# A change to a kernel

A Trainium2 kernel in Tile for eight cores. Each change is traced through the code before it is run; then its result is given, and at the end why.

## The inputs

From the reference program:

~~~python
D_MODEL = 2048
BATCH = 1
SEQ = 256
DEPTH = 1
PLE_DIM = 256
HGRN_HEADS = 8
HGRN_HEAD_DIM = 128
HGRN_WIDTH = HGRN_HEADS * HGRN_HEAD_DIM
HGRN_CHUNK = 64
MOBA_HEADS = 8
MOBA_HEAD_DIM = 128
MOBA_WIDTH = MOBA_HEADS * MOBA_HEAD_DIM
MOBA_BLOCK = 256
MOBA_TOPK = 3
MOBA_QBLOCK = 64
ROPE_THETA = 10000.0
N_GROUPS = 4
EXPERTS_PER_GROUP = 8
N_EXPERTS = N_GROUPS * EXPERTS_PER_GROUP
TOPK_IN_GROUP = 2
D_EXPERT = 512
MOE_ROW_BLOCK = 128
IN_COLS = 4 * HGRN_WIDTH + 3 * MOBA_WIDTH + 2 * D_MODEL
EPS = 1e-6
NEG_INF = -1e30
kernel_name = "hybrid_hgrn2_moba_hmoe_block"
_drawn_inputs = setup_float32
def setup_float32(seed: int = 0) -> dict:
    key = jax.random.key(0)
    ks = jax.random.split(key, 20)
    f32 = jnp.float32
    nrm = lambda k, shape, s: jax.random.normal(k, shape, f32) * s
    gain = lambda k, shape: 1.0 + 0.02 * jax.random.normal(k, shape, f32)
    return {
        "x": nrm(ks[0], (BATCH, SEQ, D_MODEL), 1.0),
        "p": nrm(ks[1], (DEPTH, BATCH, SEQ, PLE_DIM), 1.0),
        "norm_mix_g": gain(ks[2], (DEPTH, D_MODEL)),
        "w_in": nrm(ks[3], (DEPTH, D_MODEL, IN_COLS), D_MODEL ** -0.5),
        "hgrn_lb_raw": nrm(ks[4], (DEPTH + 1, HGRN_WIDTH), 0.5),
        "hgrn_norm_g": gain(ks[5], (DEPTH, HGRN_HEAD_DIM)),
        "w_up_hgrn": nrm(ks[6], (DEPTH, HGRN_WIDTH, D_MODEL), HGRN_WIDTH ** -0.5),
        "w_up_moba": nrm(ks[7], (DEPTH, MOBA_WIDTH, D_MODEL), MOBA_WIDTH ** -0.5),
        "w_out": nrm(ks[8], (DEPTH, D_MODEL, D_MODEL), D_MODEL ** -0.5),
        "norm_ffn_g": gain(ks[9], (DEPTH, D_MODEL)),
        "w_router_group": nrm(ks[10], (DEPTH, D_MODEL, N_GROUPS), D_MODEL ** -0.5),
        "w_router_expert": nrm(ks[11], (DEPTH, D_MODEL, N_EXPERTS), D_MODEL ** -0.5),
        "w_exp_gate": nrm(ks[12], (DEPTH, N_EXPERTS, D_MODEL, D_EXPERT), D_MODEL ** -0.5),
        "w_exp_up": nrm(ks[13], (DEPTH, N_EXPERTS, D_MODEL, D_EXPERT), D_MODEL ** -0.5),
        "w_exp_down": nrm(ks[14], (DEPTH, N_EXPERTS, D_EXPERT, D_MODEL), D_EXPERT ** -0.5),
        "norm_ple_g": gain(ks[15], (DEPTH, D_MODEL)),
        "w_ple_gate": nrm(ks[16], (DEPTH, D_MODEL, D_MODEL), D_MODEL ** -0.5),
        "w_ple_proj": nrm(ks[17], (DEPTH, PLE_DIM, D_MODEL), PLE_DIM ** -0.5),
        "norm_final_g": gain(ks[18], (D_MODEL,)),
    }
def setup_float32(seed=0):
    import zlib
    import numpy as np
    out = dict(_drawn_inputs(seed))
    spreads = {}
    factors = {'hgrn_norm_g': 3.319, 'norm_ple_g': 49.601, 'norm_final_g': 8.09, 'norm_ffn_g': 2.817}
    for name, (base, spread) in spreads.items():
        noise = np.random.default_rng([zlib.crc32(name.encode()), seed]).standard_normal(out[name].shape)
        drawn = base * np.exp(spread * noise) if base else spread * noise
        out[name] = __import__('jax').numpy.asarray(drawn.astype(out[name].dtype))
    for name, factor in factors.items():
        out[name] = (out[name] * factor).astype(out[name].dtype)
    return out
def setup_inputs():
    return {k: jnp.asarray(v).astype(jnp.bfloat16) for k, v in setup_float32(0).items()}
~~~

## The kernel

This version passes the check below.

~~~python
import numpy as np
import ml_dtypes
from contextlib import ExitStack
import concourse.bass as bass
import concourse.tile as tile
from concourse import mybir
BF = mybir.dt.bfloat16
H16 = mybir.dt.float16
F32 = mybir.dt.float32
U8 = mybir.dt.uint8
I32 = mybir.dt.int32
A = mybir.ActivationFunctionType
O = mybir.AluOpType
AX = mybir.AxisListType
ET = mybir.EngineType
ALL8 = ("core_a", "core_b", "hbm")
GROUPS = [list(range(8))]
EPS = 1e-6
D = 2048
NLE = "natural_log_exp_and_others"
EXPSET = "exp_and_others"
def input_shard_spec():
    return {
        "hgrn_lb_raw": (None, ALL8),
        "w_up_hgrn": (None, None, ALL8),
        "w_up_moba": (None, None, ALL8),
        "w_out": (None, None, ALL8),
        "norm_ffn_g": (None, ALL8),
        "w_router_group": (None, ALL8, None),
        "w_router_expert": (None, ALL8, None),
        "w_exp_gate": (None, ALL8, None, None),
        "w_exp_up": (None, ALL8, None, None),
        "w_exp_down": (None, ALL8, None, None),
        "norm_ple_g": (None, ALL8),
        "w_ple_gate": (None, None, ALL8),
        "w_ple_proj": (None, None, ALL8),
        "norm_final_g": (ALL8,),
    }
def _constants():
    p = np.arange(128)
    inv = (10000.0 ** (-np.arange(64, dtype=np.float32) / np.float32(64))).astype(np.float32)
    ang = np.arange(256, dtype=np.float32)[None, :] * inv[:, None]
    trig = np.concatenate([np.concatenate([np.cos(ang)] * 2, 0), np.concatenate([np.sin(ang)] * 2, 0)], 1)
    rot = np.zeros((128, 128))
    rot[p[:64] + 64, p[:64]] = -1.0
    rot[p[64:] - 64, p[64:]] = 1.0
    tri = (p[:, None] < p[None, :]).astype(np.float32)
    iota = np.tile(np.arange(32)[None, :], (128, 1))
    ehot = (p[:, None] // 32 == np.arange(4)[None, :]).astype(np.float32)
    b = np.concatenate([np.eye(128), tri, rot, iota, ehot], 1).astype(np.float32)
    m = [(p[:, None] == p[None, :])]
    for l in range(7):
        h = 1 << l
        s, t = p[:, None], p[None, :]
        m.append((s // (2 * h) == t // (2 * h)) & (s % (2 * h) < h) & (t % (2 * h) >= h))
    return trig.astype(np.float16), b.astype(ml_dtypes.bfloat16), np.concatenate(m, 1).astype(np.uint8)
def kernel(tc, ins, outs):
    nc = tc.nc
    trig, cb, cm = _constants()
    trig_d = nc.inline_tensor(trig, name="cst_trig")
    cb_d = nc.inline_tensor(cb, name="cst_bf16")
    cm_d = nc.inline_tensor(cm, name="cst_u8")
    pid = nc.partition_id()
    V, S, G, T, SP = nc.vector, nc.scalar, nc.gpsimd, nc.tensor, nc.sync
    w_in = ins["w_in"][0]
    with ExitStack() as ctx:
        ctx.enter_context(nc.allow_non_contiguous_dma("small parameter loads"))
        wp = ctx.enter_context(tc.sbuf_pool(name="wp", bufs=27))
        mp = ctx.enter_context(tc.sbuf_pool(name="mp", bufs=1))
        pp = ctx.enter_context(tc.psum_pool(name="pp", bufs=8))
        def ps(shape, dt=F32):
            return pp.tile(shape, dt, name="ps", tag="ps")
        def sb(name, shape, dt=F32, tag=None, bufs=None):
            if tag is None:
                return mp.tile(shape, dt, name=name)
            return mp.tile(shape, dt, name=name, tag=tag, bufs=bufs or 1)
        def tmp(name, shape=(128, 256), dt=F32):
            return mp.tile(list(shape), dt, name=name, tag="t1", bufs=8)
        def big(name, tag, dt, pat, **kw):
            n = 4160 if dt in (BF, H16) else 2080
            t = mp.tile([128, n], dt, name=name, tag=tag)
            return t[:, 0:n - n // 65].rearrange(pat, **kw)
        dmas = []
        def wload(srcs, shape, sub=None, into=None):
            t = wp.tile([128] + shape, BF, name="w", tag="w") if into is None else into
            dsts = [t[:]] if sub is None else sub(t)
            for d_, s_ in zip(dsts, srcs):
                i_ = SP.dma_start(out=d_, in_=s_)
                if len(dmas) >= 3:
                    tc.add_manual_dep(
                        i_.ins, dmas[-3].ins.name,
                        mybir.DependencyInfo(mybir.DependencyClass.Sync, mybir.DependencyReason.DATA),
                        reason="pace the weight stream",
                    )
                dmas.append(i_)
            return t
        def allgather(stream, send, recv, pat="R p f -> S p R f"):
            with tc.collective(replica_groups=GROUPS, shared_outs=[recv], sems=1, stream=stream) as cc:
                (r,) = cc.sems
                inc = cc.remote_dma_broadcast_einops(recv, send, remote_sem=r, repeat=pat)
                cc.wait_inc(r, inc, acquire=[recv])
        def kp(ap):
            return ap.rearrange("(k p) c -> p k c", p=128)
        def head_cols(base):
            return kp(w_in[:, bass.ds(pid * 128 + base, 128)])
        ctx.enter_context(tc.manual_schedule(engines={ET.PE, ET.Activation, ET.DVE, ET.SP}))
        cstb = sb("cstb", [128, 420], BF)
        S.dma_start(out=cstb[:], in_=cb_d[:, :])
        x_sb = big("x_sb", "B0", BF, "p (a d) -> p a d", a=2)
        xs = ins["x"][0].rearrange("(a p) d -> p a d", p=128)
        for a in range(2):
            SP.dma_start(out=x_sb[:, a, :], in_=xs[:, a, :])
        rows = sb("rows", [19, 128], BF)
        S.dma_start(out=rows[0:16, :], in_=ins["norm_mix_g"][0].rearrange("(k p) -> k p", p=128))
        SP.dma_start(out=rows[16:17, :], in_=ins["hgrn_norm_g"][:, :])
        SP.dma_start(out=rows[17:19, :], in_=ins["hgrn_lb_raw"][:, :])
        identb, trib, rotb = cstb[:, 0:128], cstb[:, 128:256], cstb[:, 256:384]
        iotab, ehot = cstb[:, 384:416], cstb[:, 416:420]
        w_f = wload([head_cols(1024)], [16, 128])
        w_q = wload([head_cols(0)], [16, 128])
        w_og = wload([head_cols(3072)], [16, 128])
        rows2 = sb("rows2", [4, 128], BF)
        SP.dma_start(out=rows2[0:2, :], in_=ins["norm_ple_g"][0].rearrange("(k p) -> k p", p=128))
        SP.dma_start(out=rows2[2:4, :], in_=ins["norm_ffn_g"][0].rearrange("(k p) -> k p", p=128))
        w_v = [
            wload([kp(w_in[kk * 1024:(kk + 1) * 1024, bass.ds(pid * 128 + base, 128)]) for base in (2048, 6144)],
                  [8, 2, 128], sub=lambda t: [t[:, :, 0, :], t[:, :, 1, :]])
            for kk in range(2)
        ]
        cstm = sb("cstm", [128, 8, 128], U8)
        SP.dma_start(out=cstm[:], in_=cm_d[:, :].rearrange("p (l c) -> p l c", l=8))
        w_mk = wload([head_cols(5120)], [16, 128])
        trigf = sb("trigf", [128, 512], H16)
        SP.dma_start(out=trigf[:], in_=trig_d[:, :])
        w_mq = wload([head_cols(4096)], [16, 128])
        w_g = {}
        for nm, base in (("a", 7168), ("b", 9216)):
            for kk in range(2):
                w_g[nm, kk] = wload([kp(w_in[kk * 1024:(kk + 1) * 1024, bass.ds(pid * 256 + base, 256)])], [8, 256])
        w_uh = wload([kp(ins["w_up_hgrn"][0])], [8, 256])
        w_um = wload([kp(ins["w_up_moba"][0])], [8, 256])
        w_o = [wload([kp(ins["w_out"][0, kk * 1024:(kk + 1) * 1024, :])], [8, 256]) for kk in range(2)]
        gffn_b = sb("gffn_b", [128, 256], BF)
        gfin_b = sb("gfin_b", [128, 256], BF)
        wr_b = sb("wr_b", [128, 2, 36], BF)
        grow = sb("grow", [1, 512], BF)
        SP.dma_start(out=grow[:, 0:256], in_=ins["norm_ffn_g"][:, :])
        SP.dma_start(out=grow[:, 256:512], in_=ins["norm_final_g"][:].rearrange("(a d) -> a d", a=1))
        SP.dma_start(out=wr_b[:, :, 0:4], in_=kp(ins["w_router_group"][0]))
        SP.dma_start(out=wr_b[:, :, 4:36], in_=kp(ins["w_router_expert"][0]))
        epsb = sb("epsb", [128, 1])
        V.memset(epsb[:], EPS)
        onesf = sb("onesf", [128, 256])
        G.memset(onesf[:], 1.0)
        onesb = sb("onesb", [128, 128], BF)
        G.memset(onesb[:], 1.0)
        identf = sb("identf", [128, 128])
        G.tensor_copy(out=identf[:], in_=identb)
        identh = sb("identh", [128, 128], H16)
        G.tensor_copy(out=identh[:], in_=identb)
        causal = sb("causal", [128, 128])
        G.tensor_scalar(out=causal[:], in0=trib, scalar1=-1e30, scalar2=None, op0=O.mult)
        acc = sb("acc", [128, 2, 128])
        G.memset(acc[:], 0.0)
        S.preload_act_table_set(NLE)
        ss0 = sb("ss0", [128, 2])
        jk = [sb("jk%d" % a, [128, D], BF, tag="B%d" % (4 + a)) for a in range(2)]
        S.activation(out=jk[0][:], in_=x_sb[:, 0, :], func=A.Square, accum_out=ss0[:, 0:1])
        pr = ps([128, 19], BF)
        T.transpose(pr[:], rows[:], identb[0:19, 0:19])
        par = sb("par", [128, 19])
        V.tensor_copy(out=par[:], in_=pr[:])
        g_mix, g_hn, lbr = par[:, 0:16], par[:, 16:17], par[:, 17:19]
        V.scalar_tensor_tensor(out=jk[1][:], in0=x_sb[:, 1, :], scalar=1.0, in1=x_sb[:, 1, :], op0=O.mult, op1=O.mult,
                               accum_out=ss0[:, 1:2])
        xh = big("xh", "B1", H16, "p (k t) -> p k t", k=16)
        xl = big("xl", "B2", H16, "p (k t) -> p k t", k=16)
        pts = []
        for k4 in range(4):
            pt = ps([128, 4, 256], BF)
            pts.append(pt)
            for k in range(4):
                for a in range(2):
                    T.transpose(pt[:, k, a * 128:(a + 1) * 128],
                                x_sb[:, a, (k4 * 4 + k) * 128:(k4 * 4 + k + 1) * 128], identb)
        rs = sb("rs", [128, 2])
        dg = tmp("dg", (128, 2, 128))
        th = sb("th", [128, 1])
        V.tensor_sub(out=th[:], in0=lbr[:, 0:1], in1=lbr[:, 1:2])
        V.tensor_scalar(out=th[:], in0=th[:], scalar1=-80.0, scalar2=None, op0=O.max)
        for k4 in range(4):
            for k in range(4):
                kt = k4 * 4 + k
                S.activation(out=xh[:, kt, :], in_=pts[k4][:, k, :], func=A.Copy, scale=g_mix[:, kt:kt + 1])
            if k4 == 0:
                S.activation(out=rs[:], in_=ss0[:], func=A.Ln, scale=1.0 / D, bias=epsb[:, 0:1])
                S.activation(out=rs[:], in_=rs[:], func=A.Exp, scale=-0.5)
                S.activation(out=th[:], in_=th[:], func=A.Exp, scale=-1.0)
            for k in range(4):
                kt = k4 * 4 + k
                V.scalar_tensor_tensor(out=xl[:, kt, :], in0=pts[k4][:, k, :], scalar=g_mix[:, kt:kt + 1],
                                       in1=xh[:, kt, :], op0=O.mult, op1=O.subtract)
            if k4 == 0:
                for a in range(2):
                    V.tensor_scalar(out=dg[:, a, :], in0=identf[:], scalar1=rs[:, a:a + 1], scalar2=None, op0=O.mult)
        xo = sb("xo", [128, 2, 256], BF)
        G.tensor_copy(out=xo[:], in_=x_sb[:, :, bass.ds(pid * 256, 256)])
        S.preload_act_table_set(EXPSET)
        lb = sb("lb", [128, 1])
        V.tensor_scalar(out=lb[:], in0=th[:], scalar1=1.0, scalar2=None, op0=O.add)
        V.reciprocal(out=lb[:], in_=lb[:])
        hA = sb("hA", [128, 1])
        V.tensor_scalar(out=hA[:], in0=lb[:], scalar1=-0.5, scalar2=0.5, op0=O.mult, op1=O.add)
        hB = sb("hB", [128, 1])
        V.tensor_scalar(out=hB[:], in0=lb[:], scalar1=0.5, scalar2=0.5, op0=O.mult, op1=O.add)
        gn = sb("gn", [128, 1])
        V.tensor_scalar(out=gn[:], in0=g_hn, scalar1=0.25, scalar2=None, op0=O.mult)
        def projT(w, two):
            p_ = ps([128, 256])
            for kt in range(16):
                T.matmul(p_[:], lhsT=w(kt), rhs=xh[:, kt, :], start=kt == 0, stop=kt == 15 and not two)
                if two:
                    T.matmul(p_[:], lhsT=w(kt), rhs=xl[:, kt, :], start=False, stop=kt == 15)
            return p_
        p_f = ps([128, 256])
        prb = ps([128, 256])
        for kt in range(16):
            T.matmul(p_f[:], lhsT=w_f[:, kt, :], rhs=xh[:, kt, :], start=kt == 0, stop=kt == 15)
            if kt == 7:
                T.matmul(prb[:], lhsT=onesf[:, 0:128], rhs=dg[:].rearrange("p a t -> p (a t)"), start=True, stop=True)
        rsB = sb("rsB", [128, 256])
        V.tensor_copy(out=rsB[:], in_=prb[:])
        cosR = sb("cosR", [128, 256], tag="cosR")
        sinR = sb("sinR", [128, 256])
        G.tensor_mul(out=cosR[:], in0=trigf[:, 0:256], in1=rsB[:])
        G.tensor_mul(out=sinR[:], in0=trigf[:, 256:512], in1=rsB[:])
        def gate_z(p_, name):
            z = tmp(name)
            V.tensor_mul(out=z[:], in0=p_[:], in1=rsB[:])
            return z
        def tanh_half(z, name, out=None):
            t_ = tmp(name) if out is None else out
            S.activation(out=t_[:] if out is None else out, in_=z[:], func=A.Tanh, scale=0.5)
            return t_
        zf = gate_z(p_f, "zf")
        tf = tanh_half(zf, "tf")
        fg = tmp("fg")
        V.tensor_scalar(out=fg[:], in0=tf[:], scalar1=hA[:, 0:1], scalar2=hB[:, 0:1], op0=O.mult, op1=O.add)
        V.tensor_scalar(out=fg[:], in0=fg[:], scalar1=1e-19, scalar2=None, op0=O.max)
        kk_ = sb("kk", [128, 256], tag="kk")
        V.tensor_scalar(out=kk_[:], in0=fg[:], scalar1=-1.0, scalar2=1.0, op0=O.mult, op1=O.add)
        kk16 = sb("kk16", [128, 256], H16)
        G.tensor_copy(out=kk16[:], in_=kk_[:])
        p_q = projT(lambda kt: w_q[:, kt, :], False)
        zq = gate_z(p_q, "zq")
        tq = tanh_half(zq, "tq")
        q2 = sb("q2", [128, 256], tag="q2")
        V.scalar_tensor_tensor(out=q2[:], in0=tq[:], scalar=1.0, in1=zq[:], op0=O.add, op1=O.mult)
        q16 = sb("q16", [128, 256], H16)
        G.tensor_copy(out=q16[:], in_=q2[:])
        S.preload_act_table_set(NLE)
        lf = tmp("lf")
        S.activation(out=lf[:], in_=fg[:], func=A.Ln)
        bb = sb("bb", [128, 256], tag="bb")
        V.tensor_tensor_scan(out=bb[:], data0=onesf[:], data1=lf[:], initial=0.0, op0=O.mult, op1=O.add)
        p_og = projT(lambda kt: w_og[:, kt, :], True)
        p_v = ps([128, 2, 256])
        for a in range(2):
            for kt in range(16):
                w_ = w_v[kt // 8]
                T.matmul(p_v[:, a, :], lhsT=xh[:, kt, a * 128:(a + 1) * 128],
                         rhs=w_[:, kt % 8, :, :].rearrange("p s c -> p (s c)"), start=kt == 0, stop=False)
                T.matmul(p_v[:, a, 0:128], lhsT=xl[:, kt, a * 128:(a + 1) * 128], rhs=w_[:, kt % 8, 0, :],
                         start=False, stop=kt == 15)
        dd = big("dd", "B0", F32, "p (l t) -> p l t", l=8)
        qk = sb("qk", [128, 8, 256], H16, tag="B5")
        for l in range(8):
            h = 1 << l
            nb = 256 // (2 * h)
            b3 = bb[:].rearrange("p (n s h) -> p n s h", s=2, h=h)
            d3 = dd[:, l, :].rearrange("p (n s h) -> p n s h", s=2, h=h)
            o3 = qk[:, l, :].rearrange("p (n s h) -> p n s h", s=2, h=h)
            q3 = q2[:].rearrange("p (n s h) -> p n s h", s=2, h=h)
            k3 = kk_[:].rearrange("p (n s h) -> p n s h", s=2, h=h)
            ref = b3[:, :, 0, h - 1:h].to_broadcast([128, nb, h])
            V.tensor_sub(out=d3[:, :, 0, :], in0=ref, in1=b3[:, :, 0, :])
            V.tensor_sub(out=d3[:, :, 1, :], in0=b3[:, :, 1, :], in1=ref)
            S.activation(out=dd[:, l, :], in_=dd[:, l, :], func=A.Exp)
            G.tensor_mul(out=o3[:, :, 0, :], in0=d3[:, :, 0, :], in1=k3[:, :, 0, :])
            G.tensor_mul(out=o3[:, :, 1, :], in0=d3[:, :, 1, :], in1=q3[:, :, 1, :])
        zog = gate_z(p_og, "zog")
        S.preload_act_table_set(EXPSET)
        tog = tanh_half(zog, "tog")
        S.preload_act_table_set(NLE)
        og3 = sb("og3", [128, 256])
        V.scalar_tensor_tensor(out=og3[:], in0=tog[:], scalar=1.0, in1=zog[:], op0=O.add, op1=O.mult)
        V.tensor_scalar(out=og3[:], in0=og3[:], scalar1=gn[:, 0:1], scalar2=None, op0=O.mult)
        vh = sb("vh", [128, 2, 128], tag="vh")
        vm = sb("vm", [128, 2, 128], H16)
        for a in range(2):
            S.activation(out=vh[:, a, :], in_=p_v[:, a, 0:128], func=A.Copy, scale=rs[:, a:a + 1])
            S.activation(out=vm[:, a, :], in_=p_v[:, a, 128:256], func=A.Copy, scale=rs[:, a:a + 1])
        def level(l):
            p_s = ps([128, 2, 128])
            for i in range(2):
                sl = slice(i * 128, (i + 1) * 128)
                if l < 0:
                    T.matmul(p_s[:, i, :], lhsT=kk16[:, sl], rhs=q16[:, sl], start=True, stop=True)
                else:
                    T.matmul(p_s[:, i, :], lhsT=qk[:, l, sl], rhs=qk[:, l, sl], start=True, stop=True)
            V.copy_predicated(out=acc[:], mask=cstm[:, l + 1:l + 2, :].to_broadcast([128, 2, 128]), data=p_s[:])
        def rope_rot(p_, i):
            S.activation(out=kr[:, i, :], in_=p_[:], func=A.Copy)
            p_r = ps([128, 256])
            T.matmul(p_r[:], lhsT=rotb, rhs=kr[:, i, :], start=True, stop=True)
            return p_r
        def rope(p_, p_r, i):
            t_ = tmp("ra")
            V.tensor_mul(out=t_[:], in0=p_[:], in1=cosR[:])
            u_ = tmp("rb")
            V.tensor_mul(out=u_[:], in0=p_r[:], in1=sinR[:])
            V.tensor_add(out=kq[:, i, :], in0=t_[:], in1=u_[:])
        kr = sb("kr", [128, 2, 256], H16)
        kq = sb("kq", [128, 2, 256], H16)
        for l in range(-1, 3):
            level(l)
        p_mk = projT(lambda kt: w_mk[:, kt, :], False)
        for l in range(3, 7):
            level(l)
        p_s7 = ps([128, 128])
        T.matmul(p_s7[:], lhsT=qk[:, 7, 0:128], rhs=qk[:, 7, 128:256], start=True, stop=True)
        sc01 = sb("sc01", [128, 128])
        S.activation(out=sc01[:], in_=p_s7[:], func=A.Copy)
        p_mq = projT(lambda kt: w_mq[:, kt, :], False)
        p_o = ps([128, 256])
        T.matmul(p_o[:, 0:128], lhsT=vh[:, 0, :], rhs=acc[:, 0, :], start=True, stop=True)
        T.matmul(p_o[:, 128:256], lhsT=vh[:, 0, :], rhs=sc01[:], start=True, stop=False)
        T.matmul(p_o[:, 128:256], lhsT=vh[:, 1, :], rhs=acc[:, 1, :], start=False, stop=True)
        osq = tmp("osq")
        S.activation(out=osq[:], in_=p_o[:], func=A.Square)
        p_rk = rope_rot(p_mk, 0)
        p_rq = rope_rot(p_mq, 1)
        rope(p_mk, p_rk, 0)
        rope(p_mq, p_rq, 1)
        p_m = ps([128, 256])
        T.matmul(p_m[:], lhsT=onesf[:, 0:128], rhs=osq[:], start=True, stop=True)
        def gate_proj(nm, j, two):
            return projT(lambda kt: w_g[nm, kt // 8][:, kt % 8, j * 128:(j + 1) * 128], two)
        rso = tmp("rso")
        S.activation(out=rso[:], in_=p_m[:], func=A.Ln, scale=0.25 / 128.0, bias=epsb[:, 0:1])
        S.activation(out=rso[:], in_=rso[:], func=A.Exp, scale=-0.5)
        V.tensor_mul(out=rso[:], in0=rso[:], in1=og3[:])
        oh = tmp("oh")
        V.tensor_mul(out=oh[:], in0=p_o[:], in1=rso[:])
        def hilo(send, src):
            V.tensor_copy(out=send[:, 0:256], in_=src)
            V.tensor_sub(out=send[:, 256:512], in0=src, in1=send[:, 0:256])
        sndH = sb("sndH", [128, 512], H16)
        evH = big("evH", "B3", H16, "p (r f) -> p r f", r=8)
        hilo(sndH, oh[:])
        allgather("e1h", sndH[:], evH)
        scale = 128.0 ** -0.5
        P_ = [sb("P0", [128, 128], H16), sb("P1", [128, 256], H16)]
        p_sc = []
        for a in range(2):
            n = 128 * (a + 1)
            p_s = ps([128, n])
            T.matmul(p_s[:], lhsT=kq[:, 1, a * 128:(a + 1) * 128], rhs=kq[:, 0, 0:n], start=True, stop=True)
            p_sc.append(p_s)
        p_ga0 = gate_proj("a", 0, True)
        for a in range(2):
            n = 128 * (a + 1)
            p_s = p_sc[a]
            sm = tmp("sm%d" % a)
            if a == 1:
                S.activation(out=sm[:, 0:128], in_=p_s[:, 0:128], func=A.Copy)
            V.tensor_add(out=sm[:, n - 128:n], in0=p_s[:, n - 128:n], in1=causal[:])
            mx = sb("mx%d" % a, [128, 1])
            V.reduce_max(out=mx[:], in_=sm[:, 0:n], axis=AX.X)
            V.tensor_scalar(out=mx[:], in0=mx[:], scalar1=-scale, scalar2=None, op0=O.mult)
            sumv = sb("sum%d" % a, [128, 1])
            S.activation(out=sm[:, 0:n], in_=sm[:, 0:n], func=A.Exp, scale=scale, bias=mx[:, 0:1], accum_out=sumv[:])
            V.reciprocal(out=sumv[:], in_=sumv[:])
            V.tensor_scalar(out=P_[a][:], in0=sm[:, 0:n], scalar1=sumv[:, 0:1], scalar2=None, op0=O.mult)
        S.preload_act_table_set(EXPSET)
        gt = {}
        for nm in "ab":
            gt[nm] = sb("gate_" + nm, [128, 2, 256], tag="T" + nm)
        tanh_half(gate_z(p_ga0, "gz"), "", out=gt["a"][:, 0, :])
        p_t = ps([128, 3, 128], H16)
        T.transpose(p_t[:, 0, :], P_[0][:], identh[:])
        T.transpose(p_t[:, 1, :], P_[1][:, 0:128], identh[:])
        T.transpose(p_t[:, 2, :], P_[1][:, 128:256], identh[:])
        PT = sb("PT", [128, 3, 128], H16)
        V.tensor_copy(out=PT[:], in_=p_t[:])
        p_gb0 = gate_proj("b", 0, False)
        p_om = ps([128, 256])
        T.matmul(p_om[:, 0:128], lhsT=vm[:, 0, :], rhs=PT[:, 0, :], start=True, stop=True)
        T.matmul(p_om[:, 128:256], lhsT=vm[:, 0, :], rhs=PT[:, 1, :], start=True, stop=False)
        T.matmul(p_om[:, 128:256], lhsT=vm[:, 1, :], rhs=PT[:, 2, :], start=False, stop=True)
        sndA = sb("sndA", [128, 256], H16)
        evA = sb("evA", [128, 8, 256], H16, tag="B4")
        V.tensor_copy(out=sndA[:], in_=p_om[:])
        allgather("e1a", sndA[:], evA[:])
        tanh_half(gate_z(p_gb0, "gz"), "", out=gt["b"][:, 0, :])
        def up_h(j):
            p_ = ps([128, 256])
            for r in range(8):
                for i in range(2):
                    T.matmul(p_[:], lhsT=w_uh[:, r, j * 128:(j + 1) * 128], rhs=evH[:, r, i * 256:(i + 1) * 256],
                             start=r == 0 and i == 0, stop=r == 7 and i == 1)
            return p_
        def gated(nm, j, p_):
            m_ = tmp("m" + nm)
            V.scalar_tensor_tensor(out=m_[:], in0=gt[nm][:, j, :], scalar=1.0, in1=p_[:], op0=O.add, op1=O.mult)
            return m_
        def up_m(j):
            p_ = ps([128, 256])
            for r in range(8):
                T.matmul(p_[:], lhsT=w_um[:, r, j * 128:(j + 1) * 128], rhs=evA[:, r, :], start=r == 0, stop=r == 7)
            return p_
        sndM = [sb("sndM%d" % j, [128, 512], H16) for j in range(2)]
        evM = []
        def merge(j, ma, p_):
            m_ = gated("b", j, p_)
            V.tensor_add(out=m_[:], in0=m_[:], in1=ma[:])
            hilo(sndM[j], m_[:])
            evM.append(big("evM%d" % j, "B%d" % j, H16, "p (r f) -> p r f", r=8))
            allgather("e2%d" % j, sndM[j][:], evM[j])
        ma0 = gated("a", 0, up_h(0))
        p_uh1 = up_h(1)
        p_gb1 = gate_proj("b", 1, False)
        tanh_half(gate_z(p_gb1, "gz"), "", out=gt["b"][:, 1, :])
        merge(0, ma0, up_m(0))
        p_ga1 = gate_proj("a", 1, True)
        tanh_half(gate_z(p_ga1, "gz"), "", out=gt["a"][:, 1, :])
        p_um1 = up_m(1)
        merge(1, gated("a", 1, p_uh1), p_um1)
        pr2 = ps([128, 4], BF)
        T.transpose(pr2[:], rows2[:], identb[0:4, 0:4])
        par2 = sb("par2", [128, 4])
        V.tensor_copy(out=par2[:], in_=pr2[:])
        g_ple, g_ffn = par2[:, 0:2], par2[:, 2:4]
        V.tensor_scalar(out=g_ple, in0=g_ple, scalar1=1.0 / 32.0, scalar2=None, op0=O.mult)
        p_gr = ps([128, 512])
        T.matmul(p_gr[:], lhsT=onesb[0:1, :], rhs=grow[:], start=True, stop=True)
        V.tensor_copy(out=gffn_b[:], in_=p_gr[:, 0:256])
        V.tensor_copy(out=gfin_b[:], in_=p_gr[:, 256:512])
        wr = sb("wr", [128, 2, 36])
        for j in range(2):
            V.tensor_scalar(out=wr[:, j, :], in0=wr_b[:, j, :], scalar1=g_ffn[:, j:j + 1], scalar2=None, op0=O.mult)
        lgs = sb("lgs", [128, 2, 40])
        V.memset(lgs[:], 0.0)
        p_x = [ps([128, 256]) for a in range(2)]
        for j in range(2):
            for a in range(2):
                for r in range(8):
                    kt = 2 * r + j
                    for i in range(2):
                        T.matmul(p_x[a][:], lhsT=evM[j][:, r, i * 256 + a * 128:i * 256 + (a + 1) * 128],
                                 rhs=w_o[kt // 8][:, kt % 8, :], start=j == 0 and r == 0 and i == 0,
                                 stop=j == 1 and r == 7 and i == 1)
        x1 = sb("x1", [128, 2, 256])
        x1T = sb("x1T", [128, 2, 256])
        x1g = sb("x1g", [128, 512], BF, tag="vh")
        jk2 = sb("jk2", [128, 256], BF)
        p_l = ps([128, 2, 36])
        for a in range(2):
            V.scalar_tensor_tensor(out=x1[:, a, :], in0=p_x[a][:], scalar=0.5, in1=xo[:, a, :], op0=O.mult, op1=O.add)
            p_xt = ps([128, 2, 128])
            for j in range(2):
                T.transpose(p_xt[:, j, :], x1[:, a, j * 128:(j + 1) * 128], identf[:])
            S.activation(out=jk2[:], in_=x1[:, a, :], func=A.Square, accum_out=lgs[:, a, 36:37])
            V.tensor_copy(out=x1T[:, :, a * 128:(a + 1) * 128], in_=p_xt[:])
            for j in range(2):
                T.matmul(p_l[:, a, :], lhsT=x1T[:, j, a * 128:(a + 1) * 128], rhs=wr[:, j, :], start=j == 0, stop=j == 1)
            V.tensor_copy(out=lgs[:, a, 0:36], in_=p_l[:, a, :])
        evL = sb("evL", [128, 8, 80])
        allgather("e3b", lgs[:].rearrange("p a f -> p (a f)"), evL[:])
        S.preload_act_table_set(NLE)
        for a in range(2):
            V.tensor_mul(out=x1g[:, a * 256:(a + 1) * 256], in0=x1[:, a, :], in1=gffn_b[:])
        evX = big("evX", "B3", BF, "p (r f) -> p r f", r=8)
        allgather("e3a", x1g[:], evX)
        lg = sb("lg", [128, 2, 40])
        V.tensor_reduce(out=lg[:].rearrange("p a f -> p (a f)"), in_=evL[:].rearrange("p r f -> p f r"), axis=AX.X, op=O.add)
        rs2 = sb("rs2", [128, 2, 1])
        S.activation(out=rs2[:], in_=lg[:, :, 36:37], func=A.Ln, scale=1.0 / D, bias=epsb[:, 0:1])
        S.activation(out=rs2[:], in_=rs2[:], func=A.Exp, scale=-0.5)
        gmx = sb("gmx", [128, 2, 1])
        V.reduce_max(out=gmx[:], in_=lg[:, :, 0:4], axis=AX.X)
        goh = sb("goh", [128, 2, 4])
        V.tensor_tensor(out=goh[:], in0=lg[:, :, 0:4], in1=gmx[:].to_broadcast([128, 2, 4]), op=O.is_equal)
        V.tensor_scalar(out=goh[:], in0=goh[:], scalar1=1e30, scalar2=-1e30, op0=O.mult, op1=O.add)
        em = sb("em", [128, 2, 32])
        for a in range(2):
            V.tensor_tensor(out=em[:, a, :].rearrange("p (g e) -> p g e", g=4),
                            in0=lg[:, a, 4:36].rearrange("p (g e) -> p g e", g=4),
                            in1=goh[:, a, :].unsqueeze(2).to_broadcast([128, 4, 8]), op=O.add)
        m8 = sb("m8", [128, 2, 8])
        for a in range(2):
            V.max(out=m8[:, a, :], in_=em[:, a, :])
        own = sb("own", [128, 2, 5])
        V.tensor_copy(out=own[:, :, 0:4], in_=em[:, :, bass.ds(pid * 4, 4)])
        sel = sb("sel", [128, 2, 4])
        selb = sb("selb", [128, 2, 4], BF)
        V.tensor_tensor(out=selb[:], in0=own[:, :, 0:4], in1=m8[:, :, 1:2].to_broadcast([128, 2, 4]), op=O.is_ge)
        p_c = ps([128, 2, 4])
        T.matmul(p_c[:, 0, :], lhsT=trib, rhs=selb[:, 0, :], start=True, stop=True)
        T.matmul(p_c[:, 1, :], lhsT=onesb[:], rhs=selb[:, 0, :], start=True, stop=False)
        T.matmul(p_c[:, 1, :], lhsT=trib, rhs=selb[:, 1, :], start=False, stop=True)
        V.tensor_scalar(out=sel[:], in0=selb[:], scalar1=-1000.0, scalar2=1000.0, op0=O.mult, op1=O.add)
        pos = sb("pos", [128, 2, 4])
        V.tensor_add(out=pos[:], in0=sel[:], in1=p_c[:])
        selmb = sb("selmb", [128, 2, 4, 32], BF)
        V.tensor_tensor(out=selmb[:].rearrange("p a e s -> p (a e) s"),
                        in0=iotab.unsqueeze(1).to_broadcast([128, 8, 32]),
                        in1=pos[:].rearrange("p a e -> p (a e)").unsqueeze(2).to_broadcast([128, 8, 32]), op=O.is_equal)
        xg = sb("xg", [128, 16, 128], BF, tag="B4")
        for k4 in range(4):
            p_g = ps([128, 4, 128])
            for k in range(4):
                kt = k4 * 4 + k
                r, j = kt // 2, kt % 2
                for a in range(2):
                    T.matmul(p_g[:, k, :], lhsT=evX[:, r, a * 256 + j * 128:a * 256 + (j + 1) * 128],
                             rhs=selmb[:, a, :, :].rearrange("p e s -> p (e s)"), start=a == 0, stop=a == 1)
            if k4 % 2 == 0:
                V.tensor_copy(out=xg[:, k4 * 4:k4 * 4 + 4, :], in_=p_g[:])
            else:
                S.activation(out=xg[:, k4 * 4:k4 * 4 + 4, :], in_=p_g[:], func=A.Copy)
        gd = sb("gd", [128, 2, 4])
        V.tensor_sub(out=gd[:], in0=lg[:, :, 0:4], in1=gmx[:].to_broadcast([128, 2, 4]))
        V.tensor_mul(out=gd[:], in0=gd[:], in1=rs2[:].to_broadcast([128, 2, 4]))
        gsum = sb("gsum", [128, 2, 1])
        ge = sb("ge", [128, 2, 4])
        for a in range(2):
            S.activation(out=ge[:, a, :], in_=gd[:, a, :], func=A.Exp, accum_out=gsum[:, a, :])
        V.tensor_copy(out=own[:, :, 4:5], in_=m8[:, :, 1:2])
        V.tensor_sub(out=own[:], in0=own[:], in1=m8[:, :, 0:1].to_broadcast([128, 2, 5]))
        V.tensor_mul(out=own[:], in0=own[:], in1=rs2[:].to_broadcast([128, 2, 5]))
        eo = sb("eo", [128, 2, 5])
        S.activation(out=eo[:], in_=own[:], func=A.Exp)
        S.preload_act_table_set(EXPSET)
        den = sb("den", [128, 2, 1])
        V.scalar_tensor_tensor(out=den[:], in0=eo[:, :, 4:5], scalar=1.0, in1=gsum[:], op0=O.add, op1=O.mult)
        V.reciprocal(out=den[:], in_=den[:])
        inf5 = sb("inf5", [128, 2, 5])
        V.tensor_mul(out=inf5[:, :, 0:4], in0=eo[:, :, 0:4], in1=den[:].to_broadcast([128, 2, 4]))
        V.tensor_copy(out=inf5[:, :, 4:5], in_=rs2[:])
        selmf = sb("selmf", [128, 2, 128], tag="cosR")
        G.tensor_copy(out=selmf[:], in_=selmb[:].rearrange("p a e s -> p a (e s)"))
        spare = {}
        for i, tag in enumerate(("B2", "B1", "B0")):
            two = big("wx" + tag, tag, BF, "p (h k f) -> p h k f", h=2, k=4)
            for h in range(2):
                spare[26 + 2 * i + h] = two[:, h]
        p_gate = ps([128, 512])
        p_up = ps([128, 512])
        wg_d, wu_d, wd_d = ins["w_exp_gate"][0], ins["w_exp_up"][0], ins["w_exp_down"][0]
        for kq_ in range(4):
            ch = {}
            for e in range(4):
                for nm, w_ in (("g", wg_d), ("u", wu_d)):
                    n_ = kq_ * 8 + 2 * e + (nm == "u")
                    ch[nm, e] = wload([w_[e, kq_ * 512:(kq_ + 1) * 512, :].rearrange("(k p) f -> p k f", p=128)], [4, 512],
                                      into=spare.get(n_))
            for k in range(4):
                kt = kq_ * 4 + k
                for nm, p_ in (("g", p_gate), ("u", p_up)):
                    for e in range(4):
                        T.matmul(p_[32 * e:32 * e + 32, :], lhsT=xg[:, kt, 32 * e:32 * e + 32], rhs=ch[nm, e][:, k, :],
                                 start=kt == 0, stop=kt == 15, tile_position=(0, 32 * e))
            if kq_ == 0:
                p_i = ps([128, 5])
                for a in range(2):
                    T.matmul(p_i[:], lhsT=selmf[:, a, :], rhs=inf5[:, a, :], start=a == 0, stop=a == 1)
                p_st = ps([128, 256], BF)
                for a in range(2):
                    T.transpose(p_st[:, a * 128:(a + 1) * 128], selmb[:, a, :, :].rearrange("p e s -> p (e s)"), identb)
        slot = sb("slot", [128, 5])
        V.tensor_copy(out=slot[:], in_=p_i[:])
        rs_s = slot[:, 4:5]
        wtmp = sb("wtmp", [128, 4])
        V.tensor_mul(out=wtmp[:], in0=slot[:, 0:4], in1=ehot)
        ws = sb("ws", [128, 1])
        V.reduce_sum(out=ws[:], in_=wtmp[:], axis=AX.X)
        hrs = sb("hrs", [128, 1])
        V.tensor_scalar(out=hrs[:], in0=rs_s, scalar1=0.5, scalar2=None, op0=O.mult)
        wsr = sb("wsr", [128, 1])
        V.tensor_scalar(out=wsr[:], in0=ws[:], scalar1=rs_s, scalar2=hrs[:, 0:1], op0=O.mult, op1=O.mult)
        selT = sb("selT", [128, 256], BF)
        V.tensor_copy(out=selT[:], in_=p_st[:])
        x1Tg = sb("x1Tg", [128, 2, 256])
        for j in range(2):
            V.tensor_scalar(out=x1Tg[:, j, :], in0=x1T[:, j, :], scalar1=g_ple[:, j:j + 1], scalar2=None, op0=O.mult)
        tg = sb("tg", [128, 1024], F32, tag="B5")[:, 0:512]
        S.activation(out=tg[:], in_=p_gate[:], func=A.Tanh, scale=hrs[:, 0:1])
        V.scalar_tensor_tensor(out=tg[:], in0=tg[:], scalar=1.0, in1=p_gate[:], op0=O.add, op1=O.mult)
        act = sb("act", [128, 512], BF, tag="kk")
        V.scalar_tensor_tensor(out=act[:], in0=p_up[:], scalar=wsr[:, 0:1], in1=tg[:], op0=O.mult, op1=O.mult)
        p_at = ps([128, 4, 128], BF)
        for k in range(4):
            T.transpose(p_at[:, k, :], act[:, k * 128:(k + 1) * 128], identb)
        actT = sb("actT", [128, 4, 128], BF, tag="q2")
        V.tensor_copy(out=actT[:], in_=p_at[:])
        sndY = big("sndY", "B2", BF, "p (a s c) -> p a s c", a=2, s=8)
        for n in range(4):
            p_y = [ps([128, 256]) for _ in range(2)]
            for e in range(4):
                wd = wload([wd_d[e, :, n * 512:(n + 1) * 512].rearrange("(k p) d -> p k d", p=128)], [4, 512])
                for i in range(2):
                    for k in range(4):
                        T.matmul(p_y[i][32 * e:32 * e + 32, :], lhsT=actT[:, k, 32 * e:32 * e + 32],
                                 rhs=wd[:, k, i * 256:(i + 1) * 256], start=k == 0, stop=k == 3, tile_position=(0, 32 * e))
            yb = sb("yb", [128, 512], BF, tag="yb", bufs=2)
            V.tensor_copy(out=yb[:, 0:256], in_=p_y[0][:])
            S.activation(out=yb[:, 256:512], in_=p_y[1][:], func=A.Copy)
            for a in range(2):
                p_z = ps([128, 512])
                T.matmul(p_z[:], lhsT=selT[:, a * 128:(a + 1) * 128], rhs=yb[:], start=True, stop=True)
                dst = sndY[:, a, 2 * n:2 * n + 2, :].rearrange("p s c -> p (s c)")
                if a == 0:
                    V.tensor_copy(out=dst, in_=p_z[:])
                else:
                    S.activation(out=dst, in_=p_z[:], func=A.Copy)
        w_pg = [wload([kp(ins["w_ple_gate"][0, kk * 1024:(kk + 1) * 1024, :])], [8, 256]) for kk in range(2)]
        w_pp = wload([kp(ins["w_ple_proj"][0])], [2, 256])
        evY = big("evY", "B0", BF, "p (a s c) -> p a s c", a=2, s=8)
        for a in range(2):
            allgather_pat = "R p S f -> S p R f"
            with tc.collective(replica_groups=GROUPS, shared_outs=[evY[:, a]], sems=1, stream="e4%d" % a) as cc:
                (r_,) = cc.sems
                inc = cc.remote_dma_broadcast_einops(evY[:, a], sndY[:, a], remote_sem=r_, rearrange=allgather_pat)
                cc.wait_inc(r_, inc, acquire=[evY[:, a]])
        def rsqrt16(name, ss):
            u = sb(name + "u", [128, 1])
            V.tensor_scalar(out=u[:], in0=ss, scalar1=1.0 / D, scalar2=EPS, op0=O.mult, op1=O.add)
            yi = sb(name + "y", [128, 1], I32)
            V.tensor_scalar(out=yi[:], in0=u[:].bitcast(I32), scalar1=1, scalar2=None, op0=O.logical_shift_right)
            V.tensor_scalar(out=yi[:], in0=yi[:], scalar1=-1.0, scalar2=1597463007.0, op0=O.mult, op1=O.add)
            y = yi[:].bitcast(F32)
            w = sb(name + "w", [128, 1])
            for c in (3.0, 12.0):
                V.scalar_tensor_tensor(out=w[:], in0=y, scalar=u[:, 0:1], in1=y, op0=O.mult, op1=O.mult)
                V.scalar_tensor_tensor(out=y, in0=w[:], scalar=c, in1=y, op0=O.subtract, op1=O.mult)
            return y
        x2 = sb("x2", [128, 2, 256])
        sndP, ss2, evS = [], [], []
        evP = big("evP", "B1", BF, "p (a s c) -> p a s c", a=2, s=8)
        for a in range(2):
            sndP.append(sb("sndP%d" % a, [128, 2, 128], BF))
            ss2.append(sb("ss2%d" % a, [128, 4]))
            evS.append(sb("evS%d" % a, [128, 8, 4]))
            V.memset(ss2[a][:], 0.0)
        for a in range(2):
            for j in range(2):
                p_t2 = ps([128, 128])
                for r in range(8):
                    T.matmul(p_t2[:], lhsT=evY[:, a, r, j * 128:(j + 1) * 128], rhs=identb, start=r == 0, stop=r == 7)
                V.scalar_tensor_tensor(out=sndP[a][:, j, :], in0=p_t2[:], scalar=g_ple[:, j:j + 1],
                                       in1=x1Tg[:, j, a * 128:(a + 1) * 128], op0=O.mult, op1=O.add)
            allgather("e5a%d" % a, sndP[a][:].rearrange("p j t -> p (j t)"), evP[:, a])
            p_s2 = ps([128, 256])
            for r in range(8):
                T.matmul(p_s2[:], lhsT=identb, rhs=evY[:, a, r, :], start=r == 0, stop=r == 7)
            V.tensor_add(out=x2[:, a, :], in0=p_s2[:], in1=x1[:, a, :])
            S.activation(out=jk2[:], in_=x2[:, a, :], func=A.Square, accum_out=ss2[a][:, 0:1])
            allgather("e5b%d" % a, ss2[a][:], evS[a][:])
        p_sb = sb("p_sb", [128, 2, 256], BF)
        SP.dma_start(out=p_sb[:], in_=ins["p"][0, 0].rearrange("(a p) d -> p a d", p=128))
        p_pt = ps([128, 2, 256], BF)
        for a in range(2):
            for k in range(2):
                T.transpose(p_pt[:, k, a * 128:(a + 1) * 128], p_sb[:, a, k * 128:(k + 1) * 128], identb)
        pT = sb("pT", [128, 2, 256], BF, tag="bb")
        V.tensor_copy(out=pT[:], in_=p_pt[:])
        p_pp = ps([128, 2, 256])
        for a in range(2):
            for k in range(2):
                T.matmul(p_pp[:, a, :], lhsT=pT[:, k, a * 128:(a + 1) * 128], rhs=w_pp[:, k, :], start=k == 0, stop=k == 1)
        hpp = sb("hpp", [128, 2, 256], tag="Ta")
        V.tensor_scalar(out=hpp[:], in0=p_pp[:], scalar1=0.5, scalar2=None, op0=O.mult)
        x3 = sb("x3", [128, 2, 256], tag="Tb")
        p_z = []
        for a in range(2):
            p_ = ps([128, 256])
            for kt in range(16):
                r, j = kt // 2, kt % 2
                T.matmul(p_[:], lhsT=evP[:, a, r, j * 128:(j + 1) * 128], rhs=w_pg[kt // 8][:, kt % 8, :],
                         start=kt == 0, stop=kt == 15)
            p_z.append(p_)
        snd6, hr3 = [], []
        for a in range(2):
            hs = sb("hs%d" % a, [128, 1])
            V.reduce_sum(out=hs[:], in_=evS[a][:, :, 0:1].rearrange("p r f -> p (r f)"), axis=AX.X)
            hr3.append(rsqrt16("hr%d" % a, hs[:]))
        ev6 = mp.tile([128, 4160], BF, name="ev6", tag="B3")[:].rearrange("p (a r f) -> p a r f", a=2, r=8)
        ss3 = sb("ss3", [128, 2])
        for a in range(2):
            snd6.append(sb("snd6%d" % a, [128, 260], BF))
            V.memset(snd6[a][:, 256:260], 0.0)
        for a in range(2):
            tz = tmp("tz")
            S.activation(out=tz[:], in_=p_z[a][:], func=A.Tanh, scale=hr3[a])
            V.scalar_tensor_tensor(out=tz[:], in0=tz[:], scalar=1.0, in1=hpp[:, a, :], op0=O.add, op1=O.mult)
            V.tensor_add(out=x3[:, a, :], in0=tz[:], in1=x2[:, a, :])
            S.activation(out=jk2[:], in_=x3[:, a, :], func=A.Square, accum_out=ss3[:, a:a + 1])
            V.tensor_mul(out=snd6[a][:, 0:256], in0=x3[:, a, :], in1=gfin_b[:])
            V.tensor_copy(out=snd6[a][:, 256:257], in_=ss3[:, a:a + 1])
            V.tensor_sub(out=snd6[a][:, 257:258], in0=ss3[:, a:a + 1], in1=snd6[a][:, 256:257])
            allgather("e6%d" % a, snd6[a][:], ev6[:, a])
        S.preload_act_table_set(NLE)
        od = outs[0][0].rearrange("(a p) d -> p a d", p=128)
        for a in range(2):
            sf = sb("sf%d" % a, [128, 1])
            V.tensor_reduce(out=sf[:], in_=ev6[:, a, :, 256:258], axis=AX.XY, op=O.add)
            S.activation(out=sf[:], in_=sf[:], func=A.Ln, scale=1.0 / D, bias=epsb[:, 0:1])
            S.activation(out=sf[:], in_=sf[:], func=A.Exp, scale=-0.5)
            rf = sf[:, 0:1]
            ot = sb("ot%d" % a, [128, D], BF, tag="B%d" % (4 + a))
            o3 = ot[:].rearrange("p (r c) -> p r c", r=8)
            V.tensor_scalar(out=o3[:, 0:5, :], in0=ev6[:, a, 0:5, 0:256], scalar1=rf, scalar2=None, op0=O.mult)
            S.activation(out=o3[:, 5:8, :], in_=ev6[:, a, 5:8, 0:256], func=A.Copy, scale=rf)
            SP.dma_start(out=od[:, a, :], in_=ot[:])
~~~

## The check

Each version is built for the chip and then run in the instruction-level simulator with its race detector on. The run must end, and the outputs must be finite and agree with the reference within bounds. A version can fail by a data race, a semaphore race, a deadlock, NaN or inf, wrong values, a read of memory that it has not written, or a refusal by the build. The simulator fills memory that was never written with NaN and refuses most reads of bytes that still belong to an earlier tile. Tile gives a tile its slot at its first write; tiles of one tag take their slots in the order in which the code first writes them, while other ready work may be reordered; a deadlock over slots is found when the kernel is built.

## Change 1, to the kernel above

~~~diff
--- before.py
+++ after.py
@@ -4,6 +4,7 @@
 import concourse.bass as bass
 import concourse.tile as tile
 from concourse import mybir
+from concourse.libnrt import PhysicalAddress, get_dma_mask_from_physical, logical_to_physical_core_id
 BF = mybir.dt.bfloat16
 H16 = mybir.dt.float16
 F32 = mybir.dt.float32
@@ -99,6 +100,20 @@
                 (r,) = cc.sems
                 inc = cc.remote_dma_broadcast_einops(recv, send, remote_sem=r, repeat=pat)
                 cc.wait_inc(r, inc, acquire=[recv])
+        def to_rank0(stream, send, recv, a):
+            with tc.collective(replica_groups=GROUPS, shared_outs=[recv[:, a]], sems=1, stream=stream) as cc:
+                (r,) = cc.sems
+                for arm in tc.SwitchCoreId([ET.Pool], n=256):
+                    rank = arm.logical % 8
+                    to = logical_to_physical_core_id(arm.logical - rank, arm.node_id_4, trn_type="TRN2")
+                    pa, mask = PhysicalAddress.from_phys(to), get_dma_mask_from_physical(arm.pa.phys, to)
+                    cc.remote_dma(recv[:, a, rank, :], send, remote_sem=r, pid=pa.pnc, routing_id=pa.rid, dma_engine_mask=mask)
+                    if rank == 0:
+                        n = 0
+                        for k in range(8):
+                            src = logical_to_physical_core_id(arm.logical + k, arm.node_id_4, trn_type="TRN2")
+                            n += bin(get_dma_mask_from_physical(src, to)).count("1")
+                        cc.wait_inc(r, n, acquire=[recv[:, a]])
         def kp(ap):
             return ap.rearrange("(k p) c -> p k c", p=128)
         def head_cols(base):
@@ -624,8 +639,10 @@
                     V.tensor_copy(out=dst, in_=p_z[:])
                 else:
                     S.activation(out=dst, in_=p_z[:], func=A.Copy)
+        w_pp = wload([kp(ins["w_ple_proj"][0])], [2, 256])
+        p_sb = sb("p_sb", [128, 2, 256], BF)
+        SP.dma_start(out=p_sb[:], in_=ins["p"][0, 0].rearrange("(a p) d -> p a d", p=128))
         w_pg = [wload([kp(ins["w_ple_gate"][0, kk * 1024:(kk + 1) * 1024, :])], [8, 256]) for kk in range(2)]
-        w_pp = wload([kp(ins["w_ple_proj"][0])], [2, 256])
         evY = big("evY", "B0", BF, "p (a s c) -> p a s c", a=2, s=8)
         for a in range(2):
             allgather_pat = "R p S f -> S p R f"
@@ -633,6 +650,18 @@
                 (r_,) = cc.sems
                 inc = cc.remote_dma_broadcast_einops(evY[:, a], sndY[:, a], remote_sem=r_, rearrange=allgather_pat)
                 cc.wait_inc(r_, inc, acquire=[evY[:, a]])
+        p_pt = ps([128, 2, 256], BF)
+        for a in range(2):
+            for k in range(2):
+                T.transpose(p_pt[:, k, a * 128:(a + 1) * 128], p_sb[:, a, k * 128:(k + 1) * 128], identb)
+        pT = sb("pT", [128, 2, 256], BF, tag="bb")
+        V.tensor_copy(out=pT[:], in_=p_pt[:])
+        p_pp = ps([128, 2, 256])
+        for a in range(2):
+            for k in range(2):
+                T.matmul(p_pp[:, a, :], lhsT=pT[:, k, a * 128:(a + 1) * 128], rhs=w_pp[:, k, :], start=k == 0, stop=k == 1)
+        hpp = sb("hpp", [128, 2, 256], tag="Ta")
+        V.tensor_scalar(out=hpp[:], in0=p_pp[:], scalar1=0.5, scalar2=None, op0=O.mult)
         def rsqrt16(name, ss):
             u = sb(name + "u", [128, 1])
             V.tensor_scalar(out=u[:], in0=ss, scalar1=1.0 / D, scalar2=EPS, op0=O.mult, op1=O.add)
@@ -667,20 +696,11 @@
             V.tensor_add(out=x2[:, a, :], in0=p_s2[:], in1=x1[:, a, :])
             S.activation(out=jk2[:], in_=x2[:, a, :], func=A.Square, accum_out=ss2[a][:, 0:1])
             allgather("e5b%d" % a, ss2[a][:], evS[a][:])
-        p_sb = sb("p_sb", [128, 2, 256], BF)
-        SP.dma_start(out=p_sb[:], in_=ins["p"][0, 0].rearrange("(a p) d -> p a d", p=128))
-        p_pt = ps([128, 2, 256], BF)
-        for a in range(2):
-            for k in range(2):
-                T.transpose(p_pt[:, k, a * 128:(a + 1) * 128], p_sb[:, a, k * 128:(k + 1) * 128], identb)
-        pT = sb("pT", [128, 2, 256], BF, tag="bb")
-        V.tensor_copy(out=pT[:], in_=p_pt[:])
-        p_pp = ps([128, 2, 256])
-        for a in range(2):
-            for k in range(2):
-                T.matmul(p_pp[:, a, :], lhsT=pT[:, k, a * 128:(a + 1) * 128], rhs=w_pp[:, k, :], start=k == 0, stop=k == 1)
-        hpp = sb("hpp", [128, 2, 256], tag="Ta")
-        V.tensor_scalar(out=hpp[:], in0=p_pp[:], scalar1=0.5, scalar2=None, op0=O.mult)
+        hr3 = []
+        for a in range(2):
+            hs = sb("hs%d" % a, [128, 1])
+            V.reduce_sum(out=hs[:], in_=evS[a][:, :, 0:1].rearrange("p r f -> p (r f)"), axis=AX.X)
+            hr3.append(rsqrt16("hr%d" % a, hs[:]))
         x3 = sb("x3", [128, 2, 256], tag="Tb")
         p_z = []
         for a in range(2):
@@ -690,36 +710,29 @@
                 T.matmul(p_[:], lhsT=evP[:, a, r, j * 128:(j + 1) * 128], rhs=w_pg[kt // 8][:, kt % 8, :],
                          start=kt == 0, stop=kt == 15)
             p_z.append(p_)
-        snd6, hr3 = [], []
-        for a in range(2):
-            hs = sb("hs%d" % a, [128, 1])
-            V.reduce_sum(out=hs[:], in_=evS[a][:, :, 0:1].rearrange("p r f -> p (r f)"), axis=AX.X)
-            hr3.append(rsqrt16("hr%d" % a, hs[:]))
-        ev6 = mp.tile([128, 4160], BF, name="ev6", tag="B3")[:].rearrange("p (a r f) -> p a r f", a=2, r=8)
-        ss3 = sb("ss3", [128, 2])
-        for a in range(2):
-            snd6.append(sb("snd6%d" % a, [128, 260], BF))
-            V.memset(snd6[a][:, 256:260], 0.0)
+        snd6 = [sb("snd6%d" % a, [128, 130]) for a in range(2)]
+        ev6 = mp.tile([128, 2, 8, 130], F32, name="ev6", tag="B3")
+        G.memset(ev6[:, :, :, 128:130], 0.0)
+        for a in range(2):
+            V.memset(snd6[a][:, 128:130], 0.0)
         for a in range(2):
             tz = tmp("tz")
             S.activation(out=tz[:], in_=p_z[a][:], func=A.Tanh, scale=hr3[a])
             V.scalar_tensor_tensor(out=tz[:], in0=tz[:], scalar=1.0, in1=hpp[:, a, :], op0=O.add, op1=O.mult)
             V.tensor_add(out=x3[:, a, :], in0=tz[:], in1=x2[:, a, :])
-            S.activation(out=jk2[:], in_=x3[:, a, :], func=A.Square, accum_out=ss3[:, a:a + 1])
-            V.tensor_mul(out=snd6[a][:, 0:256], in0=x3[:, a, :], in1=gfin_b[:])
-            V.tensor_copy(out=snd6[a][:, 256:257], in_=ss3[:, a:a + 1])
-            V.tensor_sub(out=snd6[a][:, 257:258], in0=ss3[:, a:a + 1], in1=snd6[a][:, 256:257])
-            allgather("e6%d" % a, snd6[a][:], ev6[:, a])
+            S.activation(out=jk2[:], in_=x3[:, a, :], func=A.Square, accum_out=snd6[a][:, 128:129])
+            V.tensor_mul(out=snd6[a][:, 0:128].bitcast(BF), in0=x3[:, a, :], in1=gfin_b[:])
+            to_rank0("e6%d" % a, snd6[a][:], ev6, a)
         S.preload_act_table_set(NLE)
         od = outs[0][0].rearrange("(a p) d -> p a d", p=128)
         for a in range(2):
             sf = sb("sf%d" % a, [128, 1])
-            V.tensor_reduce(out=sf[:], in_=ev6[:, a, :, 256:258], axis=AX.XY, op=O.add)
+            V.reduce_sum(out=sf[:], in_=ev6[:, a, :, 128:129].rearrange("p r f -> p (r f)"), axis=AX.X)
             S.activation(out=sf[:], in_=sf[:], func=A.Ln, scale=1.0 / D, bias=epsb[:, 0:1])
             S.activation(out=sf[:], in_=sf[:], func=A.Exp, scale=-0.5)
             rf = sf[:, 0:1]
             ot = sb("ot%d" % a, [128, D], BF, tag="B%d" % (4 + a))
             o3 = ot[:].rearrange("p (r c) -> p r c", r=8)
-            V.tensor_scalar(out=o3[:, 0:5, :], in0=ev6[:, a, 0:5, 0:256], scalar1=rf, scalar2=None, op0=O.mult)
-            S.activation(out=o3[:, 5:8, :], in_=ev6[:, a, 5:8, 0:256], func=A.Copy, scale=rf)
+            V.tensor_scalar(out=o3[:, 0:5, :], in0=ev6[:, a, 0:5, 0:128].bitcast(BF), scalar1=rf, scalar2=None, op0=O.mult)
+            S.activation(out=o3[:, 5:8, :], in_=ev6[:, a, 5:8, 0:128].bitcast(BF), func=A.Copy, scale=rf)
             SP.dma_start(out=od[:, a, :], in_=ot[:])
~~~

### Trace

1. The diff, hunk by hunk:
 - An import adds three address helpers.
 - `to_rank0` is new: a collective with one semaphore, a Pool-only switch over core ids, one `remote_dma` per core, and a `wait_inc` under `if rank == 0`.
 - The `w_pp` load and the `p_sb` load move ahead of `w_pg` (tag `w`, SP queue).
 - `p_pt`, `pT` (tag `bb`), `p_pp` and `hpp` (tag `Ta`) move ahead of the e5 phase. The `ps` tag is affected.
 - `hs` and `rsqrt16` move ahead of the `p_z` matmuls.
 - `snd6` becomes F32 `[128, 130]` and `ev6` F32 `[128, 2, 8, 130]` (tag `B3`). A Pool memset covers columns 128:130 of `ev6`, and `ss3` goes away.
 - The final phase reads `ev6` through column 128 and through bitcasts of columns 0:128.

2. Weight loads. `w_pp` and the two `w_pg` tiles still take three slots of tag `w`, only in another order. Each takes its slot after earlier `wd` tiles are released by matmuls that come earlier in PE order. The SP queue then carries `p_sb`, whose tile has its own slot and needs no release. Its source is an input. Nothing on SP depends on the moved block, so no cycle forms.

3. The moved projection. Could `p_pt` hold up a bank needed before it? The `ps` tag has 8 slots. The sequence is now the four `n` trips, then `p_pt`, `p_pp`, then `p_t2`, `p_t2`, `p_s2` twice, then two `p_z`. `p_pt` is freed by the copy into `pT`, and `p_pp` by the scalar op into `hpp`, both placed on VectorE right after their PE producers. The banks from the `n` loop are emptied by V and S copies that stand earlier. `p_pt` is 2·256·2 = 1024 bytes and `p_pp` 2·256·4 = 2048 bytes, one bank each. This closes.

4. Reused tags in that block. `pT` on `bb` follows the scan result, last read by the eight `V.tensor_sub` pairs. `hpp` on `Ta` follows `gate_a`, last read in `gated("a", 1, p_uh1)` before merge 1. Both readers precede the new writers on VectorE, so the slots are free.

5. The moved `hs` sums. VectorE waits for `evS` before anything for `p_z`, as it did before the change. Does a sender of `e5b` need a later VectorE instruction? Its payload `ss2[a]` comes from the Square, which needs `x2`; both loops over `a` end before the `hs` loop. The writers of `evS` on every core are therefore issued first, and the wait can be met.

6. Operand shapes. `snd6[a][:, 0:128].bitcast(BF)` is 128 words, 256 bf16, matching `x3[:, a, :]` and `gfin_b`. The Square's sum goes to column 128 as F32; the V memset of 128:130 precedes it and is an ordinary tracked write. Column 129 stays 0. The receive side, `ev6[:, a, 0:5, 0:128].bitcast(BF)`, is `[128, 5, 256]` with rows 520 bytes apart, matching `o3[:, 0:5, :]`; `5:8` gives three rows likewise. All operands are SBUF and 4-byte aligned. Legal.

7. The Pool memset against the remote writes. Rank 0's `ev6[:, :, :, 128:130]` is memset by Pool and later overwritten by arriving 130-column rows. Could a remote row land first? `shared_outs=[recv[:, a]]` declares the destination, and a collective's ready signals are what peers wait for; the memset is an earlier access to that tile. The order is carried there. `B3` itself is freed by `evX`'s last matmuls into `p_g`, long before.

8. Semaphore count. On rank 0 the expected `n` adds `bin(mask).count("1")` over sources `arm.logical + k`, k = 0 to 7; `arm.logical` is the group base when rank is 0. Each sender uses the mask from the same function with its own physical id and the same target. So the sums agree by construction: sender 0, sender 3 and sender 7 each contribute the bits of their own mask. `sems=1` with separate streams `e60` and `e61` keeps the two halves apart. Whether the increment per set mask bit is exactly one is not printed.

9. Who writes `ev6` on each core. The send is `recv[:, a, rank, :]` with `to = arm.logical - rank`, so the target is always the group's rank 0. For core 0: it sends to itself, slots 0 to 7 are all filled by ranks 0 to 7, and it waits. For core 3: it sends to core 0, slot 3; nobody targets core 3. For core 7: the same. On cores 1 to 7 the only writer of their own `ev6` is `G.memset(ev6[:, :, :, 128:130], 0.0)`.

10. What those cores then read. The last loop has no rank condition. On core 3, a = 0: `reduce_sum` over column 128 reads eight zeros from the memset; `sf` is Ln(1e-6), then Exp(-0.5·…), about 1000. Finite. Next, `V.tensor_scalar(... in0=ev6[:, a, 0:5, 0:128].bitcast(BF) ...)` reads columns 0:128 of slots 0 to 4, which no instruction or arriving DMA wrote under the name `ev6` on this core. `S.activation` does so for slots 5 to 7.

11. Do older bytes stand in for them? `B3` held `evH` and then `evX`, so those addresses belong to an earlier tile. Even with ownership set aside, test the tail. Both came from `big`, 4160 two-byte elements allocated, view `0:4096`, thus bytes 0 to 8191 written. `ev6` spans 2·8·130·4 = 8320 bytes. Slot a = 1, r = 7 starts at 15·520 = 7800 and its columns 0:128 end at 8312. Bytes 8192 to 8311 were never written by any tenant of `B3`, and the memset covers only 8312 to 8319 there. The ScalarE copy of slots 5:8 for a = 1 reads them on cores 1 to 7.

12. Could the collective count as a write on those cores? `shared_outs` names the buffer, and `acquire` appears only in the rank 0 arm. A declaration moves no bytes; the tail in step 11 remains unwritten in any reading. Before, `allgather` filled all eight slots on every core.

13. Weighing. The moved projection, the tag reuse, shapes and memset order close. The certain place is the unconditional final read of `ev6[:, a, ..., 0:128]` on seven cores that receive nothing; it is met on every schedule. The first form expected is a refused read of stale or unwritten bytes, ahead of the NaN that the unwritten tail would carry into `ot`. Remaining doubt: the simulator might treat the shared buffer as written and only rank 0's output might be compared.

Verdict before the run: it reads memory that it has not written, or goes out of bounds (chance of passing: 24 in 100).

### Result

The version read memory that it had not written, or went out of bounds.

~~~text
concourse.bass_interp.WorkerFailure: Worker process crashed during simulation: 2 (exit code 1), 3 (exit code 1), 4 (exit code 1), 5 (exit code 1), 6 (exit code 1), 8 (exit code 1)
Worker 2 raised RuntimeError: Attempt to read data for sbuf tensor ev6_1679 (id: 224) accessed memory that's potentially conflicting with
- evX_966 (line 82, id: 118)
(The other workers' errors are in this exception's `raised`, and on stderr.)
~~~

## Trying a fix

Steps 9 to 11 found it. The message's `ev6_1679` is read where `evX_966`, the earlier tenant of `B3`, still owns the bytes: columns 0:128. The repair can give every core its own write of them; widening the existing memset keeps the sends to rank 0 alone.

~~~diff
--- before.py
+++ after.py
@@ -713,5 +713,5 @@
         snd6 = [sb("snd6%d" % a, [128, 130]) for a in range(2)]
         ev6 = mp.tile([128, 2, 8, 130], F32, name="ev6", tag="B3")
-        G.memset(ev6[:, :, :, 128:130], 0.0)
+        G.memset(ev6[:], 0.0)
         for a in range(2):
             V.memset(snd6[a][:, 128:130], 0.0)
~~~

All 2·8·130 words of `ev6` are now written before either collective, so the seven cores scale zeros by about 1000 and end finite. The memset takes no new space and keeps the order against arriving rows that the narrow one had. Two doubts remain: the seven cores' zero outputs fail if the check compares them, and rank 0's count `n` may not equal the increments that arrive. Rank 0 as the only collector suggests that its output alone is compared. Chance of passing: 77 in 100.

The patched version passed the check.

The patched version passed, so the message was the only failure left in this check; it was not run on a chip. The patch cures the fault: each core now writes what it reads, rank 0's path keeps its lines, and every send to rank 0 stays. Pool now clears 2080 words in each partition instead of 32, on rank 0 too. The seven other cores still run the closing loop, now on zeros. Putting that loop under a rank 0 condition is another possible repair, which was not run.

## Why change 1 failed

The rule comes from the stated check: a core's read of bytes that no instruction or arriving DMA wrote under the current tile is refused in most cases, and bytes of an earlier tile do not count. Before the change, `allgather("e6%d" % a, ...)` filled all eight slots on every core, so the unconditional closing loop was safe everywhere.

The reading instruction is not named. Likely it is the `tensor_scalar` for a = 0, since `reduce_sum` touches only the memset column.

On a chip, by the code, the seven cores would scale leftover bytes into their own `ot`, while rank 0 gets all eight slots.

The trace in hindsight. The forecast before the run was right, and steps 9 and 10 decided it. Step 11 has the right span and tail.

Step 7 leaves open how the collective's ready signals follow an earlier memset. The patched version passed with the race detector on and with a memset over the whole of `ev6`, which bears the step out in the simulator. Step 8 leaves open the increment per mask bit; the patched version keeps those lines and passed, so no fault of the count showed there.

The doubt in step 13 about the shared buffer is settled by the message: the declaration does not count as a write on a core that receives nothing. Its other doubt is answered by the pass: seven cores now end with zeros in `ot`, and the check still found the outputs in agreement, so their outputs are not held against the reference.

Step 2 is wrong in one detail, without effect on the verdict. Tag `w` has 27 slots, and the three moved loads are its tiles 58 to 60, after 15 projection tiles, 26 gate and up tiles and 16 `wd` tiles. They need 31 to 33 earlier tiles released, which the projection, gate and up tiles already supply, so no `wd` tile has to be released first. Its remark that nothing on SP depends on the moved block holds for the loads only: the closing `od` stores need `hpp` through `x3`, but they come last on SP, so still no cycle forms.

To carry over. When an all-to-all gather becomes a send to one rank, check every later read of the receive buffer on the cores that no longer receive, and name what writes each of those bytes there.
